# Hybrid block of gated state-space mixer and forget-gate attention with projections

A Trainium2 kernel in Tile, and a series of changes to it. Each change is traced through the code, then its result is given.

The kernel normalises 16 meta tokens and 512 real tokens, transposes them, and keeps them in SBUF as an F32R high part and a remainder, `uhi` and `ulo`. Four state-space groups run first, each with causal convolutions, a five-chunk state recurrence and a gated norm; eight attention head pairs follow, with forget-gate terms added inside the score matmuls. TensorE accumulates into two-bank `mm` tiles and one-bank `ax` tiles, while ScalarE and VectorE evacuate them and split results into high and low halves again. Gated projections, the output projection, a final norm and the residual end the kernel. All semaphores and slot reuse come from the framework's dependency tracking over tagged tiles, each tag having a fixed number of slots.

## The inputs

The reference program's inputs, by name, type and shape:

~~~text
x: float32 [1, 512, 1024]
meta_tokens: float32 [16, 1024]
norm_pre: float32 [1, 1024]
w_in: float32 [1, 1024, 11312]
conv_w: float32 [1, 4, 3072]
conv_b: float32 [1, 3072]
dt_bias: float32 [1, 32]
a_log: float32 [1, 32]
d_skip: float32 [1, 32]
ssd_norm: float32 [1, 2048]
fgate_bias: float32 [1, 16]
gate_bias: float32 [1, 2048]
w_proj_ssd: float32 [1, 2048, 1024]
w_proj_att: float32 [1, 1024, 1024]
w_out: float32 [1, 1024, 1024]
norm_post: float32 [1, 1024]
~~~

## The kernel

This version passes the check below.

~~~python
from contextlib import ExitStack
import concourse.bass as bass
import concourse.tile as tile
from concourse import mybir
from concourse.masks import make_identity
from concourse._compat import with_exitstack
F32 = mybir.dt.float32
I32 = mybir.dt.int32
F32R = mybir.dt.float32r
BF16 = mybir.dt.bfloat16
AF = mybir.ActivationFunctionType
ALU = mybir.AluOpType
AX = mybir.AxisListType
PSUM = bass.MemoryType.PSUM
P = 128
NM = 16
NWARM = 8
T = 512
L = NM + T
HL = L // 2
D = 1024
KD = D // P
G = 4
HG = 8
DS = 2048
EPS = 1e-6
BUFS = {"tmp": 10, "xbc": 13, "z": 4, "xp": 2, "h": 2, "big4": 4, "raw": 3, "whi": 2, "wlo": 2, "y": 2, "vt": 2}
C_Z, C_XS, C_B, C_C = 0, 2048, 4096, 4608
C_DT, C_ZA, C_Q, C_K, C_V, C_F, C_GS, C_GA = 5120, 5152, 6176, 7200, 8224, 9248, 9264, 10288
@with_exitstack
def hybrid_kernel(ctx, tc, x, meta, norm_pre, w_in, conv_w, conv_b, dt_bias, a_log, d_skip,
                  ssd_norm, fgate_bias, gate_bias, w_ps, w_pa, w_out, norm_post, out, dbg=None):
    nc = tc.nc
    x, out, w_in, w_ps, w_pa, w_out = x[0], out[0], w_in[0], w_ps[0], w_pa[0], w_out[0]
    def pool(name, bufs, **kw):
        return ctx.enter_context(tc.tile_pool(name=name, bufs=bufs, **kw))
    cst = pool("cst", 1)
    sb = pool("sb", 1)
    mmp = pool("mmp", 2, space=PSUM)
    axp = pool("axp", 4, space=PSUM)
    drp = pool("drp", 1, space=bass.MemoryType.DRAM)
    uid = [0]
    def nm(s):
        uid[0] += 1
        return f"{s}_{uid[0]}"
    def st(tag, shape, bufs, dt=F32):
        return sb.tile(shape, dt, tag=tag, name=nm(tag), bufs=bufs)
    def row(tag="tmp", shape=(P, L), dt=F32, bufs=None):
        return st(tag, list(shape), bufs or BUFS[tag], dt)
    def big4(shape=(P, 1024)):
        return st("big4", list(shape), BUFS["big4"])
    def mm_ps():
        return mmp.tile([P, 2, 512], F32, tag="mm", name=nm("mm"))
    def ax_ps():
        return axp.tile([P, 512], F32, tag="ax", name=nm("ax"))
    V, S, PE, GP = nc.vector, nc.scalar, nc.tensor, nc.gpsimd
    HE, UE, SE, YS_ACT = GP, V, V, True
    def raised(n=1):
        return tc.high_priority(offset=n * 1000000)
    nparts = [0]
    def wpart(ap, kt=KD, slots=None):
        nparts[0] += 1
        n = ap.shape[1]
        raw = st("raw", [P, KD * P], BUFS["raw"])
        hi, lo = slots or [st(t, [P, KD * P], BUFS[t], F32R) for t in ("whi", "wlo")]
        raw, hi, lo = [t[:, 0:kt * n].rearrange("p (k n) -> p k n", k=kt) for t in (raw, hi, lo)]
        with raised():
            nc.sync.dma_start(out=raw, in_=ap.rearrange("(k p) n -> p k n", p=P))
            S.copy(hi, raw)
            (GP if nparts[0] <= 1 else V).tensor_sub(lo, raw, hi.bitcast(F32))
        return hi, lo
    def wcols(c, n=P):
        return wpart(w_in[:, c:c + n])
    def gemm(outs, w, uh, ul, spans, late=False):
        hi, lo = w
        kt = len(uh)
        seq = [(hi[:, k], u[k]) for k in range(kt) for u in (uh, ul)]
        seq += [(lo[:, k], uh[k]) for k in range(kt)]
        if late:
            seq = [(w_[:, k], u[k]) for k in range(kt) for w_, u in ((hi, uh), (lo, uh), (hi, ul))]
        for i, (lw, u) in enumerate(seq):
            for o, (a, b) in zip(outs, spans):
                PE.matmul(o, lw, u[:, a:b], start=i == 0, stop=i == len(seq) - 1)
    ALLT = [(0, HL), (HL, L)]
    REAL = [(NM, L)]
    ident = cst.tile([P, P], F32, name="ident")
    make_identity(nc, ident)
    ones = row()[:, 0:P]
    GP.memset(ones, 1.0)
    causal = cst.tile([P, P], F32, name="causal")
    GP.affine_select(causal, ones, pattern=[[1, P]], compare_op=ALU.is_ge, fill=0.0, base=0,
                     channel_multiplier=-1)
    zb = row()[:, 0:P]
    GP.memset(zb, 0.0)
    maskf = row()[:, 0:P]
    GP.affine_select(maskf, zb, pattern=[[-1, P]], compare_op=ALU.is_ge, fill=-1e30, base=0,
                     channel_multiplier=1)
    maskb = cst.tile([P, P], BF16, name="maskb")
    V.tensor_copy(maskb, maskf)
    identb = cst.tile([P, P], BF16, name="identb")
    V.tensor_copy(identb, ident)
    sel = row("xbc")[:, 0:P]
    V.tensor_copy(sel, ident[:, P - 1:P].broadcast_to([P, P]))
    selm = row("xbc")[0:NM, 0:P]
    V.tensor_copy(selm, ident[0:NM, NM - 1:NM].broadcast_to([NM, P]))
    onec = cst.tile([P, 1], F32, name="onec")
    GP.memset(onec, 1.0)
    epsc = cst.tile([P, 1], F32, name="epsc")
    V.memset(epsc, EPS)
    warm = cst.tile([1, 1], F32, name="warm")
    S.activation(warm, epsc[0:1], AF.Sqrt)
    htiles = [big4() for _ in range(4)]
    xt = st("ylo", [NM, D], BUFS["y"])
    prow2 = row()[0:8, 0:P]
    prow = row()[0:120, 0:P]
    prow3 = row()[0:32, 0:P]
    def rows(o, ap):
        return o, ap.rearrange("o (t p) -> (o t) p", p=P)
    small = [[rows(prow2, norm_pre)], [],
             [(prow[0:96], conv_w.rearrange("o k (t p) -> (o k t) p", p=P)), rows(prow[96:120], conv_b)],
             [rows(prow3[0:16], ssd_norm), rows(prow3[16:32], gate_bias)]]
    with raised(4):
        nc.sync.dma_start(out=xt, in_=meta)
        for i in range(4):
            nc.sync.dma_start(out=htiles[i], in_=x[i * P:(i + 1) * P, :])
            for o, a in small[i]:
                nc.sync.dma_start(out=o, in_=a)
    dfb = cst.tile([48, 1], F32, name="dfb")
    nc.gpsimd.dma_start(out=dfb[0:32], in_=dt_bias.rearrange("o h -> h o"))
    nc.gpsimd.dma_start(out=dfb[32:48], in_=fgate_bias.rearrange("o h -> h o"))
    acol = cst.tile([32, 1], F32, name="acol")
    nc.gpsimd.dma_start(out=acol, in_=a_log.rearrange("o h -> h o"))
    drow = row()[:, 0:32]
    nc.gpsimd.dma_start(out=drow, in_=d_skip[0].partition_broadcast(P))
    rdf = st("raw", [P, KD * P], BUFS["raw"])[:, 0:KD * 48].rearrange("p (k n) -> p k n", k=KD)
    hdf = st("whi", [P, KD * P], BUFS["whi"], F32R)[:, 0:KD * 48].rearrange("p (k n) -> p k n", k=KD)
    ldf = st("wlo", [P, KD * P], BUFS["wlo"], F32R)[:, 0:KD * 48].rearrange("p (k n) -> p k n", k=KD)
    with raised():
        nc.sync.dma_start(out=rdf[:, :, 0:32], in_=w_in[:, C_DT:C_DT + 32].rearrange("(k p) n -> p k n", p=P))
        nc.sync.dma_start(out=rdf[:, :, 32:48], in_=w_in[:, C_F:C_F + 16].rearrange("(k p) n -> p k n", p=P))
        S.copy(hdf, rdf)
        GP.tensor_sub(ldf, rdf, hdf.bitcast(F32))
    def rstd(ss, n=P):
        def col(t):
            return cst.tile([P, 1], F32, name=nm(t))[0:n]
        sd, r, m = col("sd"), col("rst"), col("msq")
        S.activation(sd, ss, AF.Sqrt, bias=epsc[0:n], scale=1.0 / D)
        V.tensor_scalar(m, ss, 1.0 / D, EPS, op0=ALU.mult, op1=ALU.add)
        V.reciprocal(r, sd)
        V.scalar_tensor_tensor(m, m, -0.5, r, op0=ALU.mult, op1=ALU.mult)
        V.tensor_scalar(m, m, r, 1.5, op0=ALU.mult, op1=ALU.add)
        return r, m
    def rsqrt(ms, n, tag):
        r = cst.tile([P, n], F32, name=nm(tag))
        t = cst.tile([P, n], F32, name=nm(tag + "t"))
        V.tensor_scalar(t.bitcast(I32), ms.bitcast(I32), 1, None, op0=ALU.arith_shift_right)
        V.tensor_scalar(r.bitcast(I32), t.bitcast(I32), -1.0, float(0x5F3759DF), op0=ALU.mult,
                        op1=ALU.add)
        for _ in range(3):
            V.scalar_tensor_tensor(t, r, -0.5, r, op0=ALU.mult, op1=ALU.mult)
            V.tensor_mul(t, t, ms)
            V.scalar_tensor_tensor(r, t, 1.5, r, op0=ALU.add, op1=ALU.mult)
        return r
    pre = ExitStack()
    pre.enter_context(raised(3))
    wz = row()[:, 0:HL].bitcast(BF16)[:, 0:512]
    V.memset(wz, 1.0)
    pw = ax_ps()
    for i in range(NWARM):
        PE.matmul(pw, identb, wz, start=True, stop=True)
    sqb = st("yhi", [P, 2048], BUFS["y"])
    def square(eng, h, acc, c):
        if eng is S:
            S.activation(sqb[0:h.shape[0], c:c + h.shape[1]], h, AF.Square, accum_out=acc)
        else:
            V.scalar_tensor_tensor(sqb[0:h.shape[0], c:c + h.shape[1]], h, 1.0, h, op0=ALU.mult, op1=ALU.mult,
                                   accum_out=acc)
    sst = cst.tile([P, 8], F32, name="sst")
    def scaled(h, ss, n=P, parts=1):
        r, q = rstd(ss, n)
        w = D // parts
        for c in range(0, D, w):
            V.tensor_scalar(h[:, c:c + w], h[:, c:c + w], r, q, op0=ALU.mult, op1=ALU.mult)
    square(V, xt, sst[0:NM, 7:8], 1024)
    square(S, htiles[0], sst[:, 0:1], 0)
    scaled(xt, sst[0:NM, 7:8], NM)
    ptr = ax_ps()
    PE.transpose(ptr[:, 0:8], prow2, ident[0:8, 0:8])
    npre = cst.tile([P, 8], F32, name="npre")
    V.tensor_copy(npre, ptr[:, 0:8])
    uhi = st("uhi", [P, KD, L], 1, F32R)
    ulo = st("ulo", [P, KD, L], 1, F32R)
    tm = ax_ps()
    for k in range(KD):
        PE.transpose(tm[:, k * NM:(k + 1) * NM], xt[:, k * P:(k + 1) * P],
                     ident[0:NM, 0:NM])
    um = row()
    nb = npre.unsqueeze(2).broadcast_to([P, KD, NM])
    umv = um[:, 0:P].rearrange("p (k n) -> p k n", n=NM)
    V.tensor_mul(umv, tm[:, 0:P].rearrange("p (k n) -> p k n", n=NM), nb)
    S.copy(uhi[:, :, 0:NM], umv)
    V.tensor_sub(ulo[:, :, 0:NM], umv, uhi[:, :, 0:NM].bitcast(F32))
    for i in range(4):
        h = htiles[i]
        if i:
            square(S, h, sst[:, i:i + 1], 0)
        scaled(h, sst[:, i:i + 1], parts=2 if i == 3 else 1)
    ma, mb = mm_ps(), mm_ps()
    tps = [ax_ps(), ax_ps(), ma[:, 0], mb[:, 0], ax_ps(), ax_ps(), ma[:, 1], mb[:, 1]]
    for i in range(4):
        for k in range(KD):
            PE.transpose(tps[k][:, i * P:(i + 1) * P], htiles[i][:, k * P:(k + 1) * P], ident)
    for k in range(KD):
        S.activation(uhi[:, k, NM:L], tps[k], AF.Copy, scale=npre[:, k:k + 1])
        V.scalar_tensor_tensor(ulo[:, k, NM:L], tps[k], npre[:, k:k + 1],
                               uhi[:, k, NM:L].bitcast(F32), op0=ALU.mult, op1=ALU.subtract)
    pre.close()
    ptr = ax_ps()
    PE.transpose(ptr[:, 0:32], prow3, ident[0:32, 0:32])
    PE.transpose(ptr[:, 32:152], prow, ident[0:120, 0:120])
    hcol = cst.tile([P, 152], F32, name="hcol")
    V.tensor_scalar(hcol, ptr[:, 0:152], 0.5, None, op0=ALU.mult)
    gnorm, gbias, cw, cb = hcol[:, 0:16], hcol[:, 16:32], hcol[:, 32:128], hcol[:, 128:152]
    dcol = cst.tile([P, 16], F32, name="dcol")
    V.tensor_copy(dcol[0:64], drow[0:64, 0::2])
    V.tensor_copy(dcol[64:128], drow[64:128, 1::2])
    uh = [uhi[:, k] for k in range(KD)]
    ul = [ulo[:, k] for k in range(KD)]
    def all_tokens(w):
        ps = mm_ps()
        m = w[0].shape[2]
        gemm([ps[0:m, 0, 0:HL], ps[0:m, 1, 0:HL]], w, uh, ul, ALLT)
        return ps[0:m, :, 0:HL]
    def real_tokens(w):
        ps = mm_ps()
        gemm([ps[:, 0]], w, uh, ul, REAL)
        return ps[:, 0]
    def two(ap):
        return ap.rearrange("p (a b) -> p a b", a=2)
    sgn = cst.tile([48, 1], F32, name="sgn")
    V.memset(sgn[0:32], 1.0)
    V.memset(sgn[32:48], -1.0)
    sbias = cst.tile([48, 1], F32, name="sbias")
    V.tensor_mul(sbias, dfb, sgn)
    dps = [ax_ps()[0:48, 0:HL] for _ in range(2)]
    gemm(dps, (hdf, ldf), uh, ul, ALLT, True)
    def r48(tag="tmp"):
        return row(tag)[0:48]
    sx = r48()
    for i, (a, b) in enumerate(ALLT):
        S.activation(sx[:, a:b], dps[i], AF.Identity, bias=sbias, scale=sgn)
    se_ = row("xp", (P, L + 4))[0:48]
    GP.memset(se_[:, L:L + 1], 0.0)
    V.tensor_scalar(se_[0:32, L:L + 1], acol, -1.0, None, op0=ALU.mult)
    se = se_[:, 0:L]
    S.activation(se, sx, AF.Abs)
    S.activation(se_[:, 0:L + 1], se_[:, 0:L + 1], AF.Exp, scale=-1.0)
    na = cst.tile([32, 1], F32, name="na")
    V.tensor_scalar(na, se_[0:32, L:L + 1], -1.0, None, op0=ALU.mult)
    sz = r48()
    V.tensor_scalar(sz, se, 2.0, None, op0=ALU.add)
    V.reciprocal(sz, sz)
    V.tensor_mul(sz, sz, se)
    sw = r48()
    V.tensor_mul(sw, sz, sz)
    V.tensor_scalar(se, sw, 1.0 / 15.0, None, op0=ALU.mult)
    for d in (13, 11, 9, 7, 5, 3):
        V.scalar_tensor_tensor(se, se, 1.0 / d, sw, op0=ALU.add, op1=ALU.mult)
    V.scalar_tensor_tensor(sz, se, 1.0, sz, op0=ALU.add, op1=ALU.mult)
    V.tensor_scalar(sx, sx, 0.0, None, op0=ALU.max)
    sp = r48()
    V.scalar_tensor_tensor(sp, sz, 2.0, sx, op0=ALU.mult, op1=ALU.add)
    orow = row()[0:48]
    GP.memset(orow, 1.0)
    adt = row()[0:32]
    V.tensor_scalar(adt, sp[0:32], na, None, op0=ALU.mult)
    acs = row()[0:32]
    CH = [(0, NM)] + [(NM + i * P, NM + (i + 1) * P) for i in range(4)]
    for a, b in CH:
        V.tensor_tensor_scan(acs[:, a:b], orow[0:32, a:b], adt[:, a:b], 0.0, op0=ALU.mult,
                             op1=ALU.add)
    acs_d = drp.tile([32, L], F32, name="acs_d")
    nc.gpsimd.dma_start(out=acs_d, in_=acs)
    cp = row()[0:NM]
    spf = row()[0:NM]
    V.tensor_copy(spf, sp[32:48])
    V.tensor_tensor_scan(cp, orow[0:NM], spf, 0.0, op0=ALU.mult, op1=ALU.add)
    chi = row("tmp", dt=F32R)[0:NM]
    clo = row("tmp", dt=F32R)[0:NM]
    nhi = row("tmp", dt=F32R)[0:NM]
    nlo = row("tmp", dt=F32R)[0:NM]
    one_r = row("tmp", dt=F32R)[0:NM]
    V.tensor_copy(chi, cp)
    V.tensor_sub(clo, cp, chi.bitcast(F32))
    V.tensor_scalar(nhi, chi.bitcast(F32), -1.0, None, op0=ALU.mult)
    V.tensor_scalar(nlo, clo.bitcast(F32), -1.0, None, op0=ALU.mult)
    V.tensor_copy(one_r, orow[0:NM])
    kr_d = drp.tile([16, 4, L], F32, name="kr_d")
    qr_d = drp.tile([16, 4, L], F32, name="qr_d")
    for j, t in enumerate((chi, one_r, clo, one_r)):
        nc.gpsimd.dma_start(out=kr_d[:, j], in_=t.bitcast(F32))
    for j, t in enumerate((one_r, nhi, one_r, nlo)):
        nc.gpsimd.dma_start(out=qr_d[:, j], in_=t.bitcast(F32))
    tk = ax_ps()
    for c, (a, b) in enumerate(CH):
        PE.transpose(tk[0:b - a, c * 64:c * 64 + 32], sp[0:32, a:b], ident[0:32, 0:32])
        PE.transpose(tk[0:b - a, c * 64 + 32:c * 64 + 64], acs[:, a:b], ident[0:32, 0:32])
    dtok = cst.tile([P, 5, 64], F32, name="dtok")
    V.memset(dtok[:, 0], 0.0)
    V.tensor_copy(dtok[0:NM, 0], tk[0:NM, 0:64])
    V.tensor_copy(dtok[:, 1:5], tk[:, 64:320].rearrange("p (c x) -> p c x", x=64))
    dt_t, ac_t = dtok[:, :, 0:32], dtok[:, :, 32:64]
    lst = ax_ps()
    PE.matmul(lst[:, 0:32], selm, ac_t[0:NM, 0], start=True, stop=True)
    PE.matmul(lst[:, 32:160], sel, ac_t[:, 1:5], start=True, stop=True)
    lastv = lst[:, 0:160].rearrange("p (c h) -> p c h", h=32)
    dtd = cst.tile([P, 5, 32], F32, name="dtd")
    V.tensor_tensor(dtd, lastv, ac_t, op=ALU.subtract)
    S.activation(dtd, dtd, AF.Exp)
    V.tensor_mul(dtd, dtd, dt_t)
    dch = cst.tile([P, 5, 32], F32, name="dch")
    S.activation(dch, lastv, AF.Exp)
    eac = cst.tile([P, 5, 32], F32, name="eac")
    S.activation(eac, ac_t, AF.Exp)
    def conv(ps, ct, o):
        xp = row("xp", (P, L + 4))
        GP.memset(xp[:, 0:3], 0.0)
        with raised():
            S.copy(two(xp[:, 3:3 + L]), ps)
        S.activation(o, xp[:, 3:3 + L], AF.Identity, bias=cb[:, ct:ct + 1],
                     scale=cw[:, 72 + ct:73 + ct])
        for k in (2, 1, 0):
            V.scalar_tensor_tensor(o, xp[:, k:k + L], cw[:, 24 * k + ct:24 * k + ct + 1], o,
                                   op0=ALU.mult, op1=ALU.add)
        t = row("tmp")
        S.activation(t, o, AF.Tanh)
        V.scalar_tensor_tensor(o, t, 1.0, o, op0=ALU.add, op1=ALU.mult)
    def hb(ap, n=64):
        return ap.unsqueeze(2).broadcast_to([ap.shape[0], HG, n])
    def heads(ap):
        return ap.rearrange("p (h x) -> p h x", h=HG)
    yg = {}
    def ssd_gemm(g):
        bt, ct = row("xbc"), row("xbc")
        conv(all_tokens(wcols(C_B + g * P)), 16 + g, bt)
        conv(all_tokens(wcols(C_C + g * P)), 20 + g, ct)
        xs, zs = [], []
        for j in range(4):
            t = row("xbc")
            conv(all_tokens(wcols(C_XS + g * 512 + j * P)), 4 * g + j, t)
            xs.append(t)
        for j in range(4):
            t = row("z", (P, T))
            ps = real_tokens(wcols(C_Z + g * 512 + j * P))
            with raised():
                S.activation(t, ps, AF.Tanh, scale=0.5)
                V.scalar_tensor_tensor(t, t, 1.0, ps, op0=ALU.add, op1=ALU.mult)
            zs.append(t)
        return bt, ct, xs, zs
    def ssd_core(g, bt, ct, xs, zs):
        hs = slice(g * HG, (g + 1) * HG)
        p1, p2 = ax_ps(), ax_ps()
        for c in range(4):
            a, b = CH[c + 1]
            PE.matmul(p1[:, c * P:(c + 1) * P], bt[:, a:b], ct[:, a:b], start=True, stop=True)
        for c in range(4):
            a, b = CH[c + 1]
            PE.transpose(p2[:, c * P:(c + 1) * P], bt[:, a:b], ident)
        cbt = row("tmp", (P, 4, P))
        V.tensor_mul(cbt, p1.rearrange("p (c l) -> p c l", c=4),
                     causal.unsqueeze(1).broadcast_to([P, 4, P]))
        btok = st("vt", [P, 5, P], BUFS["vt"])
        S.copy(btok[:, 1:5], p2.rearrange("p (c l) -> p c l", c=4))
        p3 = ax_ps()
        PE.transpose(p3[0:NM, 0:P], bt[:, 0:NM], ident)
        S.copy(btok[0:NM, 0], p3[0:NM, 0:P])
        h = None
        yd = [t[:, NM:L] for t in xs]
        for c in range(5):
            a, b = CH[c]
            n = b - a
            px = ax_ps()
            for j in range(4):
                PE.transpose(px[0:n, j * P:(j + 1) * P], xs[j][:, a:b], ident)
            if c:
                xdt = row("tmp", (P, T))
                V.tensor_mul(heads(xdt), heads(px), hb(dt_t[:, c, hs]))
            if c < 4:
                xdd = row("tmp", (P, T))
                V.tensor_mul(heads(xdd[0:n]), heads(px[0:n]), hb(dtd[0:n, c, hs]))
            if c:
                ab = big4((P, HG, P))
                nc.gpsimd.dma_start(out=ab, in_=acs_d[hs, a:b].partition_broadcast(P))
                for i in range(HG):
                    V.tensor_scalar(ab[:, i], ab[:, i], ac_t[:, c, g * HG + i:g * HG + i + 1], 0.0,
                                    op0=ALU.subtract, op1=ALU.min)
                S.activation(ab, ab, AF.Exp)
                V.tensor_mul(ab, ab, cbt[:, c - 1].unsqueeze(1).broadcast_to([P, HG, P]))
                py = ax_ps()
                PE.matmul(py, ct[:, a:b], h, start=True, stop=True)
                y = row("tmp", (P, T))
                if YS_ACT:
                    for i in range(HG):
                        S.activation(y[:, i * 64:(i + 1) * 64], py[:, i * 64:(i + 1) * 64], AF.Copy,
                                     scale=eac[:, c, g * HG + i:g * HG + i + 1])
                else:
                    V.tensor_mul(heads(y), heads(py), hb(eac[:, c, hs]))
            if c < 4:
                pst = ax_ps()
                PE.matmul(pst, btok[0:n, c], xdd[0:n], start=True, stop=True)
                h2 = row("h", (P, T))
                if c == 0:
                    S.copy(h2, pst)
                else:
                    HE.tensor_mul(heads(h2), heads(h), hb(dch[:, c, hs]))
                    V.tensor_add(h2, h2, pst)
                h = h2
            if c:
                pt = ax_ps()
                for j in range(4):
                    PE.matmul(pt[:, j * P:(j + 1) * P], y[:, j * P:(j + 1) * P], ident,
                              is_transpose=True, start=j == 0, stop=False)
                for i in range(HG):
                    r = (i % 2) * 64
                    PE.matmul(pt[r:r + 64, (i // 2) * P:(i // 2 + 1) * P],
                              xdt[:, i * 64:(i + 1) * 64], ab[:, i], start=False,
                              stop=i >= HG - 2)
                o = (c - 1) * P
                for j in range(4):
                    V.scalar_tensor_tensor(
                        yd[j][:, o:o + P], yd[j][:, o:o + P], dcol[:, 4 * g + j:4 * g + j + 1],
                        pt[:, j * P:(j + 1) * P], op0=ALU.mult, op1=ALU.add)
        sm = row("tmp", (P, T))
        for j in range(4):
            UE.tensor_mul(yd[j], yd[j], zs[j])
            if j == 0:
                S.activation(sm, yd[j], AF.Square, scale=0.5)
            else:
                s2 = row("tmp", (P, T))
                S.activation(s2, yd[j], AF.Square, scale=0.5)
                SE.tensor_add(sm, sm, s2)
        pq, pm = ax_ps(), ax_ps()
        for i in range(4):
            PE.matmul(pq[:, i:i + 1], sm[:, i * P:(i + 1) * P], onec, start=True, stop=True)
        gms = cst.tile([P, 4], F32, name=nm("gms"))
        V.tensor_scalar(gms, pq[:, 0:4], 1.0 / 512, EPS, op0=ALU.mult, op1=ALU.add)
        grs = rsqrt(gms, 4, "grs")
        rb = row("tmp", (P, T))
        V.tensor_copy(rb.rearrange("p (c l) -> p c l", c=4),
                      grs.unsqueeze(2).broadcast_to([P, 4, P]))
        for i in range(4):
            PE.matmul(pm[:, i * P:(i + 1) * P], rb[:, i * P:(i + 1) * P], ident,
                      start=True, stop=True)
        yh = st("yhi", [P, 4, T], BUFS["y"], F32R)
        yl = st("ylo", [P, 4, T], BUFS["y"], F32R)
        for j in range(4):
            V.scalar_tensor_tensor(yd[j], yd[j], gnorm[:, 4 * g + j:4 * g + j + 1], pm,
                                   op0=ALU.mult, op1=ALU.mult)
        if dbg is not None:
            [nc.sync.dma_start(out=dbg["y_ssd"][g][:, j], in_=yd[j]) for j in range(4)]
        for j in range(4):
            S.copy(yh[:, j], yd[j])
            V.tensor_sub(yl[:, j], yd[j], yh[:, j].bitcast(F32))
        yg[g] = (yh, yl)
    ya = {}
    def quarters(ap, i, j):
        v = ap.rearrange("... (q d) -> ... q d", q=4)
        return v[..., i:j + 1:j - i, :]
    def att_pair(pr):
        heads2 = (2 * pr, 2 * pr + 1)
        q1, q2, k1, k2 = {}, {}, {}, {}
        ps = real_tokens(wcols(C_Q + pr * P))
        for e, hd in enumerate(heads2):
            r = slice(64 * e, 64 * e + 64)
            a, b = row("xbc", (P, T), F32R), row("z", (68, T), F32R)
            nc.gpsimd.dma_start(out=b[64:68].bitcast(F32), in_=qr_d[hd, :, NM:L])
            with raised():
                for o in (0, 64):
                    S.activation(a[o:o + 64], ps[r], AF.Copy, scale=0.125)
                V.scalar_tensor_tensor(b[0:64], ps[r], 0.125, a[r].bitcast(F32), op0=ALU.mult,
                                       op1=ALU.subtract)
            q1[hd], q2[hd] = a, b
        ps = all_tokens(wcols(C_K + pr * P))
        for e, hd in enumerate(heads2):
            r = slice(64 * e, 64 * e + 64)
            a, b = row("xbc", (P, L), F32R), row("xbc", (68, L), F32R)
            nc.gpsimd.dma_start(out=b[64:68].bitcast(F32), in_=kr_d[hd])
            with raised():
                S.copy(two(a[0:64]), ps[r])
                S.copy(two(b[0:64]), ps[r])
                V.tensor_sub(two(a[64:128]), ps[r], two(a[0:64].bitcast(F32)))
            k1[hd], k2[hd] = a, b
        ps = all_tokens(wcols(C_V + pr * P))
        t = row("xp", (P, L))
        with raised():
            S.copy(two(t), ps)
        pv, pv0 = ax_ps(), ax_ps()
        PE.transpose(pv0[0:NM, 0:P], t[:, 0:NM], ident)
        for c in range(4):
            PE.transpose(pv[:, c * P:(c + 1) * P], t[:, CH[c + 1][0]:CH[c + 1][1]], ident)
        vv = st("vt", [P, 5, 2 * P], BUFS["vt"], F32R)
        vm = vv[0:NM, 0]
        pm, pr_ = pv0[0:NM, 0:P].rearrange("p (e d) -> p e d", e=2), \
            pv.rearrange("p (c e d) -> p c e d", c=4, e=2)
        for dst, src in ((vm, pm), (vv[:, 1:5], pr_)):
            hi, lo = quarters(dst, 0, 3), quarters(dst, 1, 2)
            S.copy(hi, src)
            V.tensor_sub(lo, src, hi.bitcast(F32))
        ps = real_tokens(wcols(C_ZA + pr * P))
        zt = row("h", (P, T))
        with raised():
            S.activation(zt, ps, AF.Tanh, scale=0.5)
            V.scalar_tensor_tensor(zt, zt, 1.0, ps, op0=ALU.add, op1=ALU.mult)
        if pr % 4 == 0:
            ya[pr // 4] = (st("yhi", [P, 4, T], BUFS["y"], F32R), st("ylo", [P, 4, T], BUFS["y"], F32R))
        yt, lt = row("tmp", (P, T)), row("tmp", (P, T))
        for e in range(2):
            po = att_head(heads2[e], e, q1, q2, k1, k2, vv)
            m, l = slice(64 * e, 64 * e + 64), slice(64 - 64 * e, 128 - 64 * e)
            S.copy(lt[m], po[l])
            V.tensor_add(yt[m], po[m], lt[m])
        V.scalar_tensor_tensor(yt, yt, 0.5, zt, op0=ALU.mult, op1=ALU.mult)
        kk = pr % 4
        yh, yl = ya[pr // 4]
        if dbg is not None:
            nc.sync.dma_start(out=dbg["y_att"][pr], in_=yt)
        S.copy(yh[:, kk], yt)
        V.tensor_sub(yl[:, kk], yt, yh[:, kk].bitcast(F32))
    def att_head(hd, e, q1, q2, k1, k2, vv):
        pa, pb, pc, pd = ax_ps(), ax_ps(), ax_ps(), ax_ps()
        pieces = [(pa[:, 0:144], 0, 0, 144), (pa[:, 144:416], 1, 0, 272), (pb[:, 0:400], 2, 0, 400),
                  (pc[:, 0:HL], 3, 0, HL), (pd[:, 0:HL], 3, HL, L)]
        nmx = st("nmx", [P, 5], 2)
        rsum = st("rsum", [P, 5], 2)
        pra, prb, prc = row(), row(), row()
        pr = [pra[:, 0:144], pra[:, 144:416], prb[:, 0:400], prc]
        for n, (o, i, a, b) in enumerate(pieces):
            ts_ = slice(i * P, (i + 1) * P)
            PE.matmul(o, q1[hd][:, ts_], k1[hd][:, a:b], start=True, stop=False)
            if n != 3:
                w = o.shape[1]
                PE.matmul(o[:, w - P:w], identb, maskb, start=False, stop=False)
            PE.matmul(o, q2[hd][:, ts_], k2[hd][:, a:b], start=False, stop=True)
            V.reduce_max(nmx[:, n:n + 1], o, axis=AX.X, negate=True)
        V.tensor_tensor(nmx[:, 3:4], nmx[:, 3:4], nmx[:, 4:5], op=ALU.min)
        for n, (o, i, a, b) in enumerate(pieces):
            S.activation(pr[i][:, a:b], o, AF.Exp, bias=nmx[:, i:i + 1], accum_out=rsum[:, n:n + 1])
        V.tensor_add(rsum[:, 3:4], rsum[:, 3:4], rsum[:, 4:5])
        rinv = st("rinv", [P, 4], 2)
        V.reciprocal(rinv, rsum[:, 0:4])
        for i in range(4):
            o = pr[i]
            V.tensor_scalar(o, o, rinv[:, i:i + 1], None, op0=ALU.mult)
        t0, t1, t2, t3 = ax_ps(), ax_ps(), ax_ps(), ax_ps()
        dest = {(1, 0): t1[:, 0:128], (1, 1): t1[:, 128:256], (1, 2): t1[:, 256:384],
                (1, 3): t1[:, 384:512], (2, 1): t2[:, 0:128], (2, 2): t2[:, 128:256],
                (2, 3): t2[:, 256:384], (4, 3): t2[:, 384:512], (3, 2): t3[:, 0:128],
                (3, 3): t3[:, 128:256]}
        for i in range(4):
            PE.transpose(t0[0:NM, i * P:(i + 1) * P], pr[i][:, 0:NM], ident)
            for b in range(1, i + 2):
                s0 = NM + (b - 1) * P
                PE.transpose(dest[b, i], pr[i][:, s0:s0 + P], ident)
        ph, pl = [], []
        for src in (t0[0:NM], t1, t2, t3[:, 0:256]):
            n, w = src.shape
            hl = st("big4", [P, 2, T], BUFS["big4"], F32R)
            h, l = hl[0:n, 0, 0:w], hl[0:n, 1, 0:w]
            S.copy(h, src)
            V.tensor_sub(l, src, h.bitcast(F32))
            ph.append(h)
            pl.append(l)
        po = ax_ps()
        vs = slice(P * e, P * e + P)
        seq = []
        for p in (ph, pl):
            seq += [(vv[0:NM, 0, vs], p[0], 0), (vv[:, 1, vs], p[1], 0),
                    (vv[:, 2, vs], p[2][:, 0:384], P), (vv[:, 3, vs], p[3], 2 * P),
                    (vv[:, 4, vs], p[2][:, 384:512], 3 * P)]
        for i, (w, p, o) in enumerate(seq):
            PE.matmul(po[:, o:T], w, p, start=i == 0, stop=i == len(seq) - 1)
        return po
    msd = [None] * KD
    def s_group(g):
        yh, yl = yg[g]
        for s in range(4):
            hi, lo = wpart(w_ps[g * 512:(g + 1) * 512, s * 256:(s + 1) * 256], 4)
            for j in range(2):
                d = 2 * s + j
                c = slice(j * P, (j + 1) * P)
                ps = mm_ps()[:, 0]
                gemm([ps], (hi[:, :, c], lo[:, :, c]), [yh[:, k] for k in range(4)],
                     [yl[:, k] for k in range(4)], [(0, T)])
                if g == 0:
                    msd[d] = st("ms", [P, T], 8)
                    S.copy(msd[d], ps)
                else:
                    V.tensor_add(msd[d], msd[d], ps)
    def gates(c0, bo, cb_, ds):
        for d in ds:
            cb_(d, real_tokens(wcols(c0 + d * P)), gbias[:, bo + d:bo + d + 1])
    def g_ssd(d, ps, bias):
        t = row("xp", (P, T))
        with raised():
            S.activation(t, ps, AF.Tanh, bias=bias, scale=0.5)
        V.scalar_tensor_tensor(msd[d], t, 1.0, msd[d], op0=ALU.add, op1=ALU.mult)
    gat = [None] * KD
    def g_att(d, ps, bias):
        gat[d] = row("xbc", (P, T))
        S.activation(gat[d], ps, AF.Tanh, bias=bias, scale=0.5)
    mhl = []
    def a_part(i, fin):
        yh, yl = ya[i]
        if fin:
            mhl.extend([st("uhi", [P, KD, T], 1, F32R), st("ulo", [P, KD, T], 1, F32R)])
        for s in range(4):
            hi, lo = wpart(w_pa[i * 512:(i + 1) * 512, s * 256:(s + 1) * 256], 4)
            for j in range(2):
                d = 2 * s + j
                c = slice(j * P, (j + 1) * P)
                ps = mm_ps()[:, 0]
                gemm([ps], (hi[:, :, c], lo[:, :, c]), [yh[:, k] for k in range(4)],
                     [yl[:, k] for k in range(4)], [(0, T)])
                t = row("z", (P, T))
                V.scalar_tensor_tensor(t, gat[d], 1.0, ps, op0=ALU.add, op1=ALU.mult)
                V.tensor_add(msd[d], msd[d], t)
                if fin:
                    S.activation(mhl[0][:, d], msd[d], AF.Copy, scale=0.5)
                    V.scalar_tensor_tensor(mhl[1][:, d], msd[d], 0.5, mhl[0][:, d].bitcast(F32),
                                           op0=ALU.mult, op1=ALU.subtract)
    for g in range(G):
        ssd_core(g, *ssd_gemm(g))
        if g:
            s_group(g - 1)
    att_pair(0)
    s_group(3)
    for pr in range(1, 8):
        att_pair(pr)
        if pr < 5:
            gates(C_GS, 0, g_ssd, range(2 * pr - 2, 2 * pr))
    gates(C_GA, 8, g_att, range(8))
    a_part(0, False)
    a_part(1, True)
    mh, ml = mhl
    gpost = st("ylo", [P, D], BUFS["y"])
    nc.sync.dma_start(out=gpost, in_=norm_post[0].partition_broadcast(P))
    ot = [big4() for _ in range(4)]
    xr = [st("yhi", [P, 2, D], BUFS["y"]) for _ in range(2)]
    for i in range(2):
        nc.sync.dma_start(out=xr[i], in_=x[i * 256:(i + 1) * 256].rearrange("(t p) d -> p t d", p=P))
    fss = cst.tile([P, 4, 4], F32, name="fss")
    fpr = cst.tile([P, 4], F32, name="fpr")
    pss = []
    for s in range(4):
        if s % 2 == 0:
            m2 = [mm_ps() for _ in range(2)]
            pss.append([m2[t // 2][:, t % 2, 0:256] for t in range(4)])
        else:
            pss.append([ax_ps()[:, 0:256] for _ in range(4)])
    slots = [None] * 6
    ylast = st("ylo", [P, 2, D], BUFS["y"], F32R)
    slots += [[ylast[:, 0], ylast[:, 1]], [st("vt", [P, KD * P], BUFS["vt"], F32R) for _ in range(2)]]
    def w_o(s, kh):
        return wpart(w_out[kh * 512:(kh + 1) * 512, s * 256:(s + 1) * 256], 4, slots[2 * s + kh])
    def product(w, s, kh, t):
        hi, lo = w
        ts_ = slice(t * P, (t + 1) * P)
        seq = [(m[:, 4 * kh + k, ts_], hi[:, k]) for k in range(4) for m in (mh, ml)]
        seq += [(mh[:, 4 * kh + k, ts_], lo[:, k]) for k in range(4)]
        for i, (a, b) in enumerate(seq):
            PE.matmul(pss[s][t], a, b, start=kh == 0 and i == 0, stop=kh == 1 and i == len(seq) - 1)
    def evac(s, t):
        cs = slice(s * 256, (s + 1) * 256)
        jk = row("xp", (P, 256))
        S.activation(jk, pss[s][t], AF.Square, accum_out=fss[:, t, s:s + 1])
        V.tensor_mul(ot[t][:, cs], pss[s][t], gpost[:, cs])
    for s in range(2):
        for kh in range(2):
            w = w_o(s, kh)
            for t in range(4):
                product(w, s, kh, t)
                if kh:
                    evac(s, t)
    ws = [[w_o(s, kh) for kh in range(2)] for s in (2, 3)]
    for t in range(4):
        for s in (2, 3):
            for kh in range(2):
                product(ws[s - 2][kh], s, kh, t)
            if s == 3:
                m = fpr[:, t:t + 1]
                V.reduce_sum(m, fss[:, t, 0:3], axis=AX.X)
                V.tensor_scalar(m, m, 1.0 / D, EPS, op0=ALU.mult, op1=ALU.add)
            evac(s, t)
        sd, r = [cst.tile([P, 1], F32, name=nm(n)) for n in ("fsd", "fr")]
        ssq = fss[:, t, 3:4]
        S.activation(sd, ssq, AF.Sqrt, bias=m, scale=1.0 / D)
        V.scalar_tensor_tensor(m, ssq, 1.0 / D, m, op0=ALU.mult, op1=ALU.add)
        V.reciprocal(r, sd)
        V.scalar_tensor_tensor(m, m, -0.5, r, op0=ALU.mult, op1=ALU.mult)
        V.tensor_scalar(m, m, r, 1.5, op0=ALU.mult, op1=ALU.add)
        V.tensor_mul(r, r, m)
        nh = 2 if t == 3 else 1
        for n in range(nh):
            c = slice(n * D // nh, (n + 1) * D // nh)
            V.scalar_tensor_tensor(ot[t][:, c], ot[t][:, c], r, xr[t // 2][:, t % 2, c],
                                   op0=ALU.mult, op1=ALU.add)
            nc.sync.dma_start(out=out[t * P:(t + 1) * P, c], in_=ot[t][:, c])
TCKW = dict(schedule_with_timeline_sim=True)
_INS = ["x", "meta_tokens", "norm_pre", "w_in", "conv_w", "conv_b", "dt_bias", "a_log", "d_skip",
        "ssd_norm", "fgate_bias", "gate_bias", "w_proj_ssd", "w_proj_att", "w_out", "norm_post"]
_OUTS = [((1, 512, 1024), "float32")]
def kernel(**inputs):
    import numpy as _np
    import concourse.bacc as _bacc
    import concourse.tile as _tile
    from concourse import mybir as _mybir
    from concourse.bass_utils import run_bass_kernel_spmd as _run
    nc = _bacc.Bacc("TRN2", target_bir_lowering=False, num_devices=1)
    arrays, args = {}, []
    for name in _INS:
        a = _np.ascontiguousarray(inputs[name])
        arrays[f"in_{name}_dram"] = a
        args.append(nc.dram_tensor(f"in_{name}_dram", a.shape, _mybir.dt.from_np(a.dtype), kind="ExternalInput").ap())
    for i, (shape, dtype) in enumerate(_OUTS):
        dt = _mybir.dt.from_np(_np.dtype(dtype))
        args.append(nc.dram_tensor(f"out_{i}_dram", shape, dt, kind="ExternalOutput").ap())
    with _tile.TileContext(nc, **TCKW) as tc:
        hybrid_kernel(tc, *args)
    r = _run(nc, [arrays], core_ids=[0])
    got = tuple(r.results[0][f"out_{i}_dram"] for i in range(len(_OUTS)))
    return got[0]
~~~

## The check

Each version is built for the chip and then run in the instruction-level simulator with its race detector on. The run must end, and the outputs must be finite and agree with the reference within bounds. A version can fail by a data race (a PSUM bank conflict among them), a semaphore race, a deadlock, NaN or inf, wrong values, a read of memory that it has not written, or a refusal by the build. The simulator fills memory that was never written with NaN and refuses most reads of bytes that still belong to an earlier tile. Tile gives a tile its slot at its first write; tiles of one tag take their slots in the order in which the code first writes them, while other ready work may be reordered; a deadlock over slots is found when the kernel is built.

## Change 1, to the kernel above

~~~diff
--- before.py
+++ after.py
@@ -90,13 +90,10 @@
     causal = cst.tile([P, P], F32, name="causal")
     GP.affine_select(causal, ones, pattern=[[1, P]], compare_op=ALU.is_ge, fill=0.0, base=0,
                      channel_multiplier=-1)
-    zb = row()[:, 0:P]
-    GP.memset(zb, 0.0)
-    maskf = row()[:, 0:P]
-    GP.affine_select(maskf, zb, pattern=[[-1, P]], compare_op=ALU.is_ge, fill=-1e30, base=0,
-                     channel_multiplier=1)
-    maskb = cst.tile([P, P], BF16, name="maskb")
-    V.tensor_copy(maskb, maskf)
+    maskf = cst.tile([P, 272 + P], F32, name="maskf")
+    GP.memset(maskf, 0.0)
+    GP.affine_select(maskf[:, 272:400], maskf[:, 0:P], pattern=[[-1, P]], compare_op=ALU.is_ge, fill=-1e30,
+                     base=0, channel_multiplier=1)
     identb = cst.tile([P, P], BF16, name="identb")
     V.tensor_copy(identb, ident)
     sel = row("xbc")[:, 0:P]
@@ -449,8 +446,7 @@
         V.tensor_copy(rb.rearrange("p (c l) -> p c l", c=4),
                       grs.unsqueeze(2).broadcast_to([P, 4, P]))
         for i in range(4):
-            PE.matmul(pm[:, i * P:(i + 1) * P], rb[:, i * P:(i + 1) * P], ident,
-                      start=True, stop=True)
+            PE.transpose(pm[:, i * P:(i + 1) * P], rb[:, i * P:(i + 1) * P], ident)
         yh = st("yhi", [P, 4, T], BUFS["y"], F32R)
         yl = st("ylo", [P, 4, T], BUFS["y"], F32R)
         for j in range(4):
@@ -499,6 +495,7 @@
         for c in range(4):
             PE.transpose(pv[:, c * P:(c + 1) * P], t[:, CH[c + 1][0]:CH[c + 1][1]], ident)
         vv = st("vt", [P, 5, 2 * P], BUFS["vt"], F32R)
+        GP.memset(vv[0:64, 0].bitcast(F32), 0.0)
         vm = vv[0:NM, 0]
         pm, pr_ = pv0[0:NM, 0:P].rearrange("p (e d) -> p e d", e=2), \
             pv.rearrange("p (c e d) -> p c e d", c=4, e=2)
@@ -537,14 +534,13 @@
         for n, (o, i, a, b) in enumerate(pieces):
             ts_ = slice(i * P, (i + 1) * P)
             PE.matmul(o, q1[hd][:, ts_], k1[hd][:, a:b], start=True, stop=False)
-            if n != 3:
-                w = o.shape[1]
-                PE.matmul(o[:, w - P:w], identb, maskb, start=False, stop=False)
             PE.matmul(o, q2[hd][:, ts_], k2[hd][:, a:b], start=False, stop=True)
-            V.reduce_max(nmx[:, n:n + 1], o, axis=AX.X, negate=True)
+            m = maskf[:, 0:b - a] if n == 3 else maskf[:, 400 - (b - a):400]
+            V.tensor_tensor_reduce(pr[i][:, a:b], o, m, -1.0, 3e38, ALU.add, ALU.min, nmx[:, n:n + 1])
         V.tensor_tensor(nmx[:, 3:4], nmx[:, 3:4], nmx[:, 4:5], op=ALU.min)
         for n, (o, i, a, b) in enumerate(pieces):
-            S.activation(pr[i][:, a:b], o, AF.Exp, bias=nmx[:, i:i + 1], accum_out=rsum[:, n:n + 1])
+            S.activation(pr[i][:, a:b], pr[i][:, a:b], AF.Exp, bias=nmx[:, i:i + 1], scale=-1.0,
+                         accum_out=rsum[:, n:n + 1])
         V.tensor_add(rsum[:, 3:4], rsum[:, 3:4], rsum[:, 4:5])
         rinv = st("rinv", [P, 4], 2)
         V.reciprocal(rinv, rsum[:, 0:4])
@@ -557,15 +553,18 @@
                 (2, 3): t2[:, 256:384], (4, 3): t2[:, 384:512], (3, 2): t3[:, 0:128],
                 (3, 3): t3[:, 128:256]}
         for i in range(4):
-            PE.transpose(t0[0:NM, i * P:(i + 1) * P], pr[i][:, 0:NM], ident)
+            PE.transpose(t0[0:32, i * P:(i + 1) * P], pr[i][:, 0:32], ident)
             for b in range(1, i + 2):
                 s0 = NM + (b - 1) * P
                 PE.transpose(dest[b, i], pr[i][:, s0:s0 + P], ident)
         ph, pl = [], []
-        for src in (t0[0:NM], t1, t2, t3[:, 0:256]):
+        for src in (t0[0:32], t1, t2, t3[:, 0:256]):
             n, w = src.shape
             hl = st("big4", [P, 2, T], BUFS["big4"], F32R)
             h, l = hl[0:n, 0, 0:w], hl[0:n, 1, 0:w]
+            if n == 32:
+                h, l = hl[0:32, 0], hl[32:64, 0]
+                meta = hl[0:64, 0]
             S.copy(h, src)
             V.tensor_sub(l, src, h.bitcast(F32))
             ph.append(h)
@@ -574,9 +573,10 @@
         vs = slice(P * e, P * e + P)
         seq = []
         for p in (ph, pl):
-            seq += [(vv[0:NM, 0, vs], p[0], 0), (vv[:, 1, vs], p[1], 0),
+            seq += [(vv[:, 1, vs], p[1], 0),
                     (vv[:, 2, vs], p[2][:, 0:384], P), (vv[:, 3, vs], p[3], 2 * P),
                     (vv[:, 4, vs], p[2][:, 384:512], 3 * P)]
+        seq.append((vv[0:64, 0, vs], meta, 0))
         for i, (w, p, o) in enumerate(seq):
             PE.matmul(po[:, o:T], w, p, start=i == 0, stop=i == len(seq) - 1)
         return po
~~~

The change moves the causal mask out of PSUM into a V.tensor_tensor_reduce against an SBUF maskf, replaces the rb matmuls with transposes, and folds both meta-token products into one 64-row matmul. Two things are to be checked: whether each maskf slice lines up with its piece and nmx keeps the sign Exp needs, and whether rows 0:64 of vv[:, 0] pair every row of meta with its right value.

`maskf` has 400 columns: 0:272 are zero, and 272:400 hold -1e30 where the key is later than the query. The pieces are 144, 272, 400, 264 and 264 columns wide. All but `n == 3` take `maskf[:, 400 - (b - a):400]`, so the triangle covers the last 128 keys, which are the query block's own; for `n == 4` these are keys 400 to 527. `n == 3` stops at key 264 and gets zeros. The reduce stores -(s + m) in `pr[i]` and its minimum, the negated maximum, in `nmx`. Exp with `scale=-1.0` then forms s + m - max, as needed.

`GP.memset` zeroes rows 0:64 and `vm` then fills rows 0:16, which meet the high halves of the meta tokens' probabilities. Rows 16:32 and 48:64 of `meta` are real tokens that `vv[:, 1, vs]` already covers; zeros remove them. Rows 32:48, the meta remainders `src - h`, also meet zeros. What is lost is the rounding remainder of 16 probabilities: precision, not a key. Each transpose of an `rb` block leaves in `pm` the block transposed, as the product with `ident` did.

Verdict: it passes the check.

Result: the version passed the check.

## Change 2, on top of change 1

~~~diff
--- before.py
+++ after.py
@@ -503,6 +503,7 @@
             hi, lo = quarters(dst, 0, 3), quarters(dst, 1, 2)
             S.copy(hi, src)
             V.tensor_sub(lo, src, hi.bitcast(F32))
+        S.copy(vv[32:32 + NM, 0], vm.bitcast(F32))
         ps = real_tokens(wcols(C_ZA + pr * P))
         zt = row("h", (P, T))
         with raised():
@@ -553,7 +554,7 @@
                 (2, 3): t2[:, 256:384], (4, 3): t2[:, 384:512], (3, 2): t3[:, 0:128],
                 (3, 3): t3[:, 128:256]}
         for i in range(4):
-            PE.transpose(t0[0:32, i * P:(i + 1) * P], pr[i][:, 0:32], ident)
+            PE.transpose(t0[0:NM, i * P:(i + 1) * P], pr[i][:, 0:NM], ident)
             for b in range(1, i + 2):
                 s0 = NM + (b - 1) * P
                 PE.transpose(dest[b, i], pr[i][:, s0:s0 + P], ident)
~~~

The change copies vm into rows 32 to 47 of vv[:, 0] and narrows the transposes into t0 from 32 columns of pr to NM. Two things are to be checked: whether every row of t0[0:32] that S.copy and V.tensor_sub read has been written, and whether vv[32:32 + NM, 0] holds the finished values of vm when the meta matmul reads it.

`PE.transpose(t0[0:NM, i * P:(i + 1) * P], pr[i][:, 0:NM], ident)` runs for four values of `i` and fills partitions 0:16 of `t0` over 512 columns. The loop below still takes `t0[0:32]` as `src`. No line writes partitions 16:32 of `t0`, and the Trainium skill's page "PSUM — Partial Sum Buffer" states that the unnamed partitions of a written quadrant keep their data. Tag `ax` has four slots for all `ax_ps()` tiles, so those 16 rows still belong to earlier `ax` tiles. `S.copy(h, src)` reads them first, because `V.tensor_sub(l, src, h.bitcast(F32))` waits for `h`. The read of `t0` breaks there.

The other place holds: `vm` gets quarters 0 and 3 from `S.copy(hi, src)` and quarters 1 and 2 from `V.tensor_sub`, and the tracked dependency on `vv` puts the copy to rows 32:48 after both and before the matmul. On a chip the finite leftovers would meet the zero rows 16:32 and 48:64 of `vv[:, 0]`, so only the simulator's rule is broken.

Verdict: it reads memory that it has not written, or goes out of bounds.

Result: the version read memory that it had not written, or went out of bounds.

~~~text
RuntimeError: Attempt to read data for psum tensor ax_640_4388 (id: 177) accessed memory that's potentially conflicting with
  - ax_570_3956 (line 55, id: 158)
  - ax_631_4352 (line 55, id: 174)
~~~

## Change 3, on top of change 1

~~~diff
--- before.py
+++ after.py
@@ -503,6 +503,7 @@
             hi, lo = quarters(dst, 0, 3), quarters(dst, 1, 2)
             S.copy(hi, src)
             V.tensor_sub(lo, src, hi.bitcast(F32))
+        S.copy(vv[32:32 + NM, 0], vm.bitcast(F32))
         ps = real_tokens(wcols(C_ZA + pr * P))
         zt = row("h", (P, T))
         with raised():
~~~

The change adds one S.copy that places the meta-token rows vm at partitions 32 to 47 of vv[:, 0]. Two things are to be checked: whether rows 16:32 and 48:64 of vv[:, 0] are zero against the extra rows of meta, and whether the copied rows meet the low halves of the same tokens in meta[32:64].

`GP.memset(vv[0:64, 0].bitcast(F32), 0.0)` writes all 256 columns of rows 0:64. Two later groups of writes touch that block: the quarters of `vm` in rows 0:16, and the new copy in rows 32:48. Both overlap the memset's bytes in one tile, so they are ordered after it, and rows 16:32 and 48:64 stay zero. The opposite rows of `meta` come from `pr[i][:, 16:32]`, the first 16 real tokens. Their high halves and remainders are written and finite, so their products are zero; those tokens are counted once, through `vv[:, 1, vs]`.

The copy reads `vm` after both quarter writes, and `vm` is already F32R, so row 32 + t of `vv[:, 0]` equals row t. In `meta`, `S.copy(h, src)` puts the high half of token t at row t, and `V.tensor_sub(l, src, h.bitcast(F32))` puts its remainder at row 32 + t. The 64-row matmul therefore sums high times v and low times v for each of the 16 tokens, with every row it reads written.

Verdict: it passes the check.

Result: the version passed the check.

## Change 4, on top of change 3

~~~diff
--- before.py
+++ after.py
@@ -446,7 +446,8 @@
         V.tensor_copy(rb.rearrange("p (c l) -> p c l", c=4),
                       grs.unsqueeze(2).broadcast_to([P, 4, P]))
         for i in range(4):
-            PE.transpose(pm[:, i * P:(i + 1) * P], rb[:, i * P:(i + 1) * P], ident)
+            PE.matmul(pm[:, i * P:(i + 1) * P], rb[:, i * P:(i + 1) * P], ident,
+                      start=True, stop=True)
         yh = st("yhi", [P, 4, T], BUFS["y"], F32R)
         yl = st("ylo", [P, 4, T], BUFS["y"], F32R)
         for j in range(4):
@@ -495,7 +496,6 @@
         for c in range(4):
             PE.transpose(pv[:, c * P:(c + 1) * P], t[:, CH[c + 1][0]:CH[c + 1][1]], ident)
         vv = st("vt", [P, 5, 2 * P], BUFS["vt"], F32R)
-        GP.memset(vv[0:64, 0].bitcast(F32), 0.0)
         vm = vv[0:NM, 0]
         pm, pr_ = pv0[0:NM, 0:P].rearrange("p (e d) -> p e d", e=2), \
             pv.rearrange("p (c e d) -> p c e d", c=4, e=2)
~~~

The change restores the matmuls of rb against ident in ssd_core and removes the GP.memset of vv[0:64, 0] in att_pair. Two things are to be checked: whether the restored matmuls put in pm the same values as the transposes did, and whether every row of vv[0:64, 0, vs] that the meta matmul reads has been written with the value it needs.

Each restored matmul has one block of `rb` as `lhsT`, `ident` as `rhs`, and `start=True, stop=True` on its own 128 columns. It computes the block transposed times the identity, which is what the transpose left in `pm`, so this place holds.

The remaining writes to `vv[:, 0]` are the quarters of `vm` in rows 0:16 and `S.copy(vv[32:32 + NM, 0], vm.bitcast(F32))` in rows 32:48. The stationary operand is `vv[0:64, 0, vs]`, so rows 16:32 and 48:64 are read without a write. In `att_pair(0)` with `e` equal to 0, `vs` selects words 0:128. The only earlier tiles of tag `vt` are the four `btok`, whose index 0 occupies those words and was written only in `btok[0:NM, 0]`. Rows 16:32 and 48:64 of those words were never written by any tile, and the meta matmul reads them. A chip would be harmed too: rows 16:32 of `meta` hold probabilities of real tokens, which would weight whatever those bytes contain and add it to `po`.

Verdict: it reads memory that it has not written, or goes out of bounds.

Result: the version read memory that it had not written, or went out of bounds.

~~~text
RuntimeError: Attempt to read data for sbuf tensor vt_620_4306 (id: 474) accessed memory that's partially uninitialized
~~~
